# A change to a kernel

A Trainium2 kernel in raw Bass. Each change is traced through the code before it is run; then its result is given, and at the end why.

## The inputs

From the reference program:

~~~python
D_MODEL = 1024
BATCH = 1
SEQ = 256
DEPTH = 2
GRID_W = 64
CTX_LEN = 256
HEAD_DIM = 64
ATTN_WIDTH = D_MODEL // 2
N_Q_HEADS = ATTN_WIDTH // HEAD_DIM
N_KV_HEADS = 2
Q_GROUP = N_Q_HEADS // N_KV_HEADS
KV_WIDTH = N_KV_HEADS * HEAD_DIM
ATTN_SCALE = HEAD_DIM ** -0.5
Q_BLOCK = 128
ROPE_THETA = 10000.0
POOL_WINDOWS = (2, 4, 8, 16)
POOL_WIDTH = D_MODEL - ATTN_WIDTH
POOL_GROUP_DIM = POOL_WIDTH // len(POOL_WINDOWS)
IN_A_WIDTH = ATTN_WIDTH + 2 * KV_WIDTH + POOL_WIDTH
OUT_A_WIDTH = ATTN_WIDTH + POOL_WIDTH
CHUNK = 128
GMLP_WIDTH = D_MODEL
GMLP_GROUPS = 8
GMLP_GROUP_DIM = GMLP_WIDTH // GMLP_GROUPS
D_FF = 2816
N_MOD = 9
EPS = 1e-6
N_EVEN = (DEPTH + 1) // 2
N_ODD = DEPTH // 2
CHUNK_2 = 64
ROPE_BASE = 10000.0
RET_HEADS = 4
RET_DIM = 128
RET_VDIM = 128
ATT_HEADS = 8
ATT_DIM = 64
ATT_LEFT_CHUNKS = 8
REL_CLIP = 128
REL_SIZE = CHUNK_2 - 1 + REL_CLIP + 1
SB_HEADS = 16
SB_DIM = 64
SB_BLOCK = 128
N_EXPERTS = 16
N_GROUPS = 4
TOP_K = 2
D_EXPERT = 512
def setup_inputs(seed=0):
    out = dict(first_inputs(seed))
    for name, value in second_inputs(seed + 1).items():
        if name != "x":
            out[name + "_2"] = value
    return out
def setup_inputs(seed=0):
    import zlib
    import numpy as np
    out = dict(_drawn_inputs(seed))
    spreads = {}
    factors = {'qk_norm_g': 5.309,
     'norm1_g_2': 4.371,
     'att_q_norm_g_2': 5.34,
     'att_k_norm_g_2': 7.848,
     'att_rel_bias_2': 3.883}
    for name, (base, spread) in spreads.items():
        noise = np.random.default_rng([zlib.crc32(name.encode()), seed]).standard_normal(out[name].shape)
        drawn = base * np.exp(spread * noise) if base else spread * noise
        out[name] = __import__('jax').numpy.asarray(drawn.astype(out[name].dtype))
    for name, factor in factors.items():
        out[name] = (out[name] * factor).astype(out[name].dtype)
    return out
~~~

## The kernel

This version passes the check below. Parts that the changes do not touch are left out, as marked.

~~~python
from contextlib import ExitStack
import numpy as np
import concourse.bass as bass
from concourse import mybir
ALU = mybir.AluOpType
ACT = mybir.ActivationFunctionType
AX = mybir.AxisListType
F32 = mybir.dt.float32
F32R = mybir.dt.float32r
P = 128
D = 1024
KT = D // P
S = 256
TT = S // P
FF = 2816
FT = FF // P
# ... lines 17 to 21 left out
NE, NG, DE = 16, 4, 512
ET = DE // P
REL = 192
BIG = 1e30
UW = KT * 2 * P
CAP = 96
GROUP = 4
MOE_SLOTS = 5
MOE_ORDER = [(0, i) for i in range(4)]
# ... lines 31 to 33 left out
MOE_AT = {unit: _p for _p, unit in enumerate(MOE_ORDER)}
SLOTS = 4
# ... lines 36 to 185 left out
    before = np.concatenate([strict, np.ones((P, P)), strict], 1)
# ... lines 187 to 190 left out
        self.eng, self.sem, self.n = eng, sem, 0
# ... lines 192 to 215 left out
def program(nc, x_in, cols_in, tabs_in, pool_w_in, w_sp_in, b_sp_in, router_in, router_b_in, rel_in,
            mod_w, mod_dual, mod_rows, up_w, down_w, lin_w, moe_w, ext_dram, out):
    with ExitStack() as ctx:
        def sb(name, shape):
            return ctx.enter_context(nc.sbuf_tensor(name, shape, F32))
        def sem(name):
            return ctx.enter_context(nc.semaphore(name))
        def rounded(name, at, shape):
            return nc.alloc_sbuf_tensor_at(name, shape, F32R, offset=at)
# ... lines 225 to 229 left out
        X = sb("X", [P, KT, 2 * S])
# ... lines 231 to 233 left out
        H_LOW, H_HIGH = h_parts[:, :, 0:S], h_parts[:, :, S:2 * S]
        G_at = -(-nc.sbuf_base // 32) * 32
# ... lines 236 to 240 left out
        CB_at = -(-nc.sbuf_base // 32) * 32
# ... lines 242 to 245 left out
        pool_w = sb("pool_w", [P, 4, P])
# ... lines 247 to 266 left out
        PS = ctx.enter_context(nc.psum_tensor("PS", [P, 8, BANK], F32))
        full = [sem(f"weights_full{s}") for s in range(SLOTS)]
        moe_full = [sem(f"moe_full{s}") for s in range(MOE_SLOTS)]
        unit_done = sem("unit_done")
# ... lines 271 to 295 left out
            sem(n) for n in ("re_scores", "re_decayed", "re_out", "re_kept"))
        sb_scores, sb_z, sb_log, sb_l, sb_sums, sb_w, sb_a, sb_out, sb_kept = (
            sem(n) for n in ("sb_scores", "sb_z", "sb_log", "sb_l", "sb_sums", "sb_w", "sb_a", "sb_out", "sb_kept"))
        ro_psum, ro_scores, ro_masks, ro_ranks, ro_listed = (
            sem(n) for n in ("ro_psum", "ro_scores", "ro_masks", "ro_ranks", "ro_listed"))
        ht_psum, ht_ready, ht_low = sem("ht_psum"), sem("ht_ready"), sem("ht_low")
        w_high, w_low = sem("w_high"), sem("w_low")
# ... lines 303 to 311 stand in the diff
        hr_ready = sem("hr_ready")
        ld_cond, scales_ready = sem("ld_cond"), sem("scales_ready")
        h_high, h_low = sem("h_high"), sem("h_low")
        stored, eps_ready = sem("stored"), sem("eps_ready")
        def tab(name):
            return tabs[:, TAB[name]]
        def col(name):
# ... lines 319 to 337 left out
        GATED_LOW = rounded("GATED_LOW", G_at + gated_at * 4, [P, 6, S])
        GATED_HIGH = rounded("GATED_HIGH", G_at + (gated_at + 6 * S) * 4, [P, 6, S])
# ... lines 340 to 373 left out
        late_at = tabs_at + TAB["cos_axial"].start * 4
        assert TAB["band"].stop - TAB["cos_axial"].start >= GROUP * KT * CAP + D + TT * GROUP * CAP + 2 * S
        WIDE = GROUP * CAP
        H0 = nc.alloc_sbuf_tensor_at("H0", [P, KT, 2 * S], F32, offset=late_at)
        H0_LOW = rounded("H0_LOW", late_at, [P, KT, 2 * S])
        W0_HIGH = [rounded(f"W0_HIGH{i}", late_at + (KT * 2 * S + i * UW) * 4, [P, UW])[:, :] for i in range(2)]
        G0_HIGH0 = rounded("G0_HIGH0", late_at + (KT * 2 * S + 2 * UW) * 4, [P, 2 * S])
        assert late_at + (KT * 2 * S + 2 * UW + 2 * S) * 4 <= b_sp_at + 8 * P * 4
        sg_parts = rounded("sg_parts", SG_at, [P, 4, BANK])
        cat_parts = rounded("cat_parts", CAT_at, [P, 4, BANK])
# ... lines 384 to 389 left out
            return cat_parts[:, 3, :] if j == 21 else (h_parts if at < 8 else H0_LOW)[:, at % 8, :]
        def ffn_high(f, n):
            return W0_HIGH[n % 2] if f == 0 else FFN_HIGH[(FFN_BUFFER0[f] + n) % 4]
        def down_tiles(ap):
            return ap.rearrange("p (d t c) -> p t d c", t=2, d=KT)
        def down0_tiles(ap, v):
            n = len(DOWN0[v])
            return ap[:, 0:n * 4 * P].rearrange("p (d t c) -> p t d c", t=n, d=4)
        HTH = rounded("HTH", CAT_at, [P, TT, D])
        HTL = (rounded("HTL0", CB_at + KT * WIDE * 4, [P, D]), rounded("HTL1", late_at + KT * WIDE * 4, [P, D]))
        HXH = (rounded("HXH0", CB_at, [P, KT * WIDE]), rounded("HXH1", G_at, [P, KT * WIDE]))
        HXL = (rounded("HXL0", late_at, [P, KT * WIDE]), rounded("HXL1", G_at + KT * WIDE * 4, [P, KT * WIDE]))
        at = 2 * KT * WIDE
        W_FLAT = [rounded(f"W_HIGH{i}", G_at + (at + i * UW) * 4, [P, UW]) for i in range(2)]
        at += 2 * UW
        GXH, GXL = (rounded(name, G_at + (at + i * ET * CAP) * 4, [P, ET * CAP]) for i, name in enumerate(("GXH", "GXL")))
# ... lines 406 to 412 stand in the diff
        def w_high_tiles(i):
            return (W_FLAT[i % 3][:, :].rearrange("p (k c) -> p k c", k=KT) if i % 3 < 2 else H_HIGH)
        PLACE_W = small[:, 26:28]
        TURN = rounded("TURN", roots_at, [P, 400])
        TURN_W = rounded("TURN_W", roots_at + 400 * 4, [P, TT, NE, 2])
        def turn_side(e, t):
            first = (e % 2) * (P + 4) + (2 if t == 0 else 0)
# ... lines 420 to 440 left out
        def _(sp):
            def load(u, g, turns, count, width, src):
                if isinstance(count, int) and UNIT0["o_in"] <= count - 1 < UNIT0["o_in"] + SLOTS:
                    count = UNIT0["moe0"] + SLOTS + 1 + O_IN_TAKES[u % SLOTS]
                wait(sp, unit_done, count - SLOTS)
                dst = ring[:, u % SLOTS, 0:width]
                if len(src.shape) == 3:
                    dst = dst.rearrange("p (d n) -> p d n", d=src.shape[1])
                sp.dma_start(dst, src).then_inc(full[u % SLOTS], 16)
            def source(w, i):
                return w[bass.ds(i, 1)].rearrange("a p n -> p (a n)")
            def stream(name, n, w, first, width=UW, peel=0):
                u0 = UNIT0[name]
                repeat(sp, n, SLOTS, lambda g, s, i: load(u0 + s, g, 1, i + (u0 + 1), width,
                                                          source(w, i + first)), peel)
            def chunk_in(n):
# ... lines 457 to 459 left out
                def put(dst, src):
                    sp.dma_start(dst, src).then_inc(rows_full[n % 4], 16)
# ... lines 462 to 491 left out
            def moe(l):
                u0 = UNIT0[f"moe{l}"]
                for p, (e, i) in enumerate(MOE_ORDER):
                    free = u0 + p - MOE_SLOTS + 1 if p >= MOE_SLOTS else u0 - SLOTS + MOE_TAKES[moe_slot(l, p)] + 1
                    sp.wait_ge(unit_done, free)
                    sp.dma_start(moe_ring[:, moe_slot(l, p), :], moe_w[6 * (NE * l + e) + i])\
                        .then_inc(moe_full[moe_slot(l, p)], 16)
            def rest_pass(l):
                sems = rest[l]
                u0 = UNIT0[f"moe{l}"]
                sp.wait_ge(ro_listed, l + 1)
                with sp.If(sp.value_load(over[0:1, 0:1], min_val=0, max_val=1) > 0):
                    sp.wait_ge(unit_done, u0 + NE * 6)
# ... lines 505 to 526 left out
            for half in range(2):
                d = slice(4 * half, 4 * half + 4)
                sp.wait_ge(x_updated, UPDATES["moe1"] - 4 + 4 * half)
                sp.dma_start(out[:, d, :], X[:, d, 0:S]).then_inc(stored, 16)
            sp.wait_ge(stored, 32)
        @block.tensor
        def _(pe):
            mm, tr = pe.matmul, pe.transpose
            def arrived(u, g=0, turns=0):
                pe.wait_ge(full[u % SLOTS], g * (16 * turns) + landed(u))
            def mod_unit(i):
# ... lines 538 to 541 left out
                last.then_inc(unit_done, 1)
# ... lines 543 to 545 left out
            def first_mods():
                u0 = UNIT0["mod"]
# ... lines 548 to 580 left out
            def sums(f, i):
                for g in PLAN[f][i]["sums"]:
                    column_sums(g)
# ... lines 584 to 603 left out
            def up0():
                pe.wait_ge(mods_ready, 1)
                first = UNIT0["up0"]
                for i in range(FT):
                    pe.wait_ge(w_low, SPLIT0["up0"] + i + 1)
                    wait(pe, g_ready, i - 1)
                    high, low = by_tile(ffn_high(0, i)), by_tile(ring_low[:, (first + i) % SLOTS, 0:UW])
                    pairs = ((high, h_parts), (high, H0_LOW), (low, h_parts))
# ... lines 612 to 628 left out
            def down0():
                pe.wait_ge(g_ready, FT - 1)
                pe.wait_ge(rows_taken, 1)
                for v, tiles in enumerate(DOWN0):
                    half, final = v // 6, v % 6 == 5
                    pe.wait_ge(w_low, SPLIT0["down0"] + v + 1)
                    high = down0_tiles(W0_HIGH[(FT + v) % 2], v)
                    low = down0_tiles(ring_low[:, (UNIT0["down0"] + v) % SLOTS, :], v)
                    def products(t, d):
# ... lines 638 to 642 left out
                        pairs = ((high, g0_high(j)), (high, g_parts[:, j, :]), (low, g0_high(j)))
                        for i, (a, b) in enumerate(pairs):
                            last = mm(PS[:, DOWN0_BANK[4 * half + d], :], a[:, t, d, :], b,
                                      start=(v % 6 + t + i == 0), stop=(final and t == len(tiles) - 1 and i == 2),
                                      skip_group_check=True)
# ... lines 648 to 668 left out
            def ffn(f):
                norm_n, first = FFNS[f][0], UNIT0[f"ffn{f}"]
                for n, (kind, i) in enumerate(FFN_UNITS):
                    pe.wait_ge(w_low, SPLIT0[f"ffn{f}"] + n + 1)
                    high, low = ffn_high(f, n), ring_low[:, (first + n) % SLOTS, 0:UW]
                    if kind == "up":
                        pe.wait_ge(g_ready, FT * f + i - 1)
                        high, low = by_tile(high), by_tile(low)
                        pairs = ((high, H_HIGH), (high, H_LOW), (low, H_HIGH))
# ... lines 678 to 692 left out
                    else:
                        high, low = down_tiles(high), down_tiles(low)
                        def products(t, d):
# ... lines 696 to 698 left out
                            pairs = ((high, GATED_HIGH), (high, GATED_LOW), (low, GATED_HIGH))
                            for p, (a, b) in enumerate(pairs):
                                last = mm(PS[:, bank, half * S:(half + 1) * S], a[:, t, d, :], b[:, at, :],
                                          start=(j + p + half == 0), stop=(j == FT - 1 and p == 2),
                                          skip_group_check=True)
# ... lines 704 to 723 left out
            def in_pairs(name, i, high):
                slot_i = (UNIT0[name] + i) % SLOTS
                if name in SPLIT0:
                    low = by_tile(ring_low[:, slot_i, 0:UW])
                    return (high, H_HIGH), (high, H_LOW), (low, H_HIGH)
                return ((slot(slot_i), H[:, :, 0:S]),)
            def lead_products(name, n):
                pairs = in_pairs(name, 0, in_high(name, 0))
                for k in range(KT):
                    (h_split if name in SPLIT0 else h_arrived)(n, k)
                    for c in range(2):
                        for j, (w, h) in enumerate(pairs):
                            last = mm(PS[:, 0, c * S:(c + 1) * S], w[:, k, c * P:(c + 1) * P], h[:, k, :],
                                      start=(k + c + j == 0), stop=(k == KT - 1 and j == len(pairs) - 1),
                                      skip_group_check=True)
                return last
            def in_products(name, i, s, dst, weights_move, at):
                pairs = in_pairs(name, i, in_high(name, i))
# ... lines 742 to 774 left out
            def out_proj(name, n):
                u0 = UNIT0[name]
# ... lines 777 to 801 left out
            def attention(which, behind_two=None):
                first = 0 if which == "a" else 16
                for r in range(11):
# ... lines 805 to 835 left out
                    if r >= 3:
# ... lines 837 to 842 left out
                        for k in range(keys):
                            for half in range(2):
# ... lines 845 to 848 left out
                                last = mm(PS[64 * half:64 * half + 64, 6 + i % 2, t * P:(t + 1) * P], v,
                                          PT[:, half, k * P:(k + 1) * P], start=(k == 0), stop=(k == keys - 1),
                                          skip_group_check=True)
                        last.then_inc(at_out, 2)
            def mixer_a():
                u0 = UNIT0["a_in"]
# ... lines 855 to 972 left out
            def moe(l):
                u0, v0, e0 = UNIT0[f"moe{l}"], SPLIT0[f"moe{l}"], NE * l
# ... lines 975 to 1000 left out
                def gather(g, d, bank):
                    for t in range(TT):
                        low = HTL[t][:, d * P:(d + 1) * P]
# ... lines 1004 to 1006 left out
                def turn_list(e):
                    words = LIST[e // GROUP % 2][:, :, e % GROUP * CAP:(e % GROUP + 1) * CAP]
                    pe.wait_ge(place_ready, e0 + e + 1)
# ... lines 1010 to 1013 left out
                def scatter(e):
                    pe.wait_ge(mo_tready, e0 + e + 1)
                    for d in range(KT):
                        if d == 0 and e < NE - 1:
                            pe.wait_ge(mo_y, 2 * (e0 + e) + 2)
                        if d % 4 == 0 and e == NE - 1:
                            pe.wait_ge(mo_y, 2 * (e0 + e) + d // 4 + 1)
                        for i, y in enumerate((YGH, YGL)):
                            last = mm(PS[:, 4 + d // 2, (d % 2) * S:(d % 2 + 1) * S], y[0:CAP, d * P:(d + 1) * P],
                                      LIST_T[0:CAP, e % 2, :], start=(e == 0 and d % 2 == 0 and i == 0),
                                      stop=(e == NE - 1 and d % 2 == 1 and i == 1), skip_group_check=True)
# ... lines 1025 to 1027 left out
                for d in range(KT):
                    if d == 4:
                        pe.wait_ge(ht_low, 4 * (l + 1))
                    if d >= 3:
                        pe.wait_ge(mo_gathered, 32 * l + d - 2)
                    gather(0, d, d % 3)
                turn_list(0)
                def unit(e, i):
                    p = MOE_AT[e, i]
                    pe.wait_ge(w_low, v0 + p + 1)
# ... lines 1038 to 1044 stand in the diff
                        pe.wait_ge(w_low, v0 + p + 1)
# ... lines 1046 to 1078 stand in the diff
                        pe.wait_ge(mo_gathered, 32 * l + KT * (group + 1) + 2 * part + 2)
                    pe.wait_ge(mo_gtready, e0 + e + 1)
                    for h in range(2):
                        high, low = unit(e, 4 + h)
                        for n in range(2):
                            for f in range(2):
                                part_g = slice((2 * h + f) * CAP, (2 * h + f + 1) * CAP)
                                cut = slice(4 * f + 2 * n, 4 * f + 2 * n + 2)
                                for i, (x, w) in enumerate(((GXH, high), (GXH, low), (GXL, high))):
                                    last = mm(PS[0:CAP, n, :].rearrange("p (a c) -> p a c", a=2), x[:, part_g],
                                              w[:, cut, :], start=(h + f + i == 0),
                                              stop=(h + f + i == 4), skip_group_check=True)
                        last.then_inc(unit_done, 1)
                def down_last():
                    e = NE - 1
                    for _ in range(7):
                        mm(PS[:, 2, 0:P], tab("ident"), tab("ident"), start=True, stop=True)
                    pe.wait_ge(mo_gtready, e0 + e + 1)
                    units = [unit(e, 4 + h) for h in range(2)]
                    for n in range(2):
                        for h, (high, low) in enumerate(units):
                            for f in range(2):
                                part_g = slice((2 * h + f) * CAP, (2 * h + f + 1) * CAP)
                                cut = slice(4 * f + 2 * n, 4 * f + 2 * n + 2)
                                for i, (x, w) in enumerate(((GXH, high), (GXH, low), (GXL, high))):
                                    last = mm(PS[0:CAP, n, :].rearrange("p (a c) -> p a c", a=2), x[:, part_g],
                                              w[:, cut, :], start=(h + f + i == 0),
                                              stop=(h + f + i == 4), skip_group_check=True)
                            if n:
                                last.then_inc(unit_done, 1)
                        if n == 0:
                            last.then_inc(y_half, 1)
                for e in range(NE):
                    group, part = e // GROUP, e % GROUP
# ... lines 1113 to 1124 stand in the diff
                    if e:
                        scatter(e - 1)
                    if group + 1 < NE // GROUP:
                        if part == 0:
                            pe.wait_ge(mo_sel, 4 * l + group + 2)
# ... lines 1130 to 1136 stand in the diff
            def rest_pass(l, spilled):
                sems = rest[l]
                with pe.If(spilled > 0):
                    pe.wait_ge(mo_y, 2 * NE * (l + 1))
                    comb = work[:, 17, :].rearrange("p (t e) -> p t e", t=TT)
                    for t in range(TT):
                        last = tr(PS[0:NE, 1, t * P:(t + 1) * P], comb[:, t, :], tab("ident"))
                    last.then_inc(sems["tpsum"], 1)
                    pe.wait_ge(sems["t"], 1)
                    for e in range(NE):
                        if e % 2 == 0 and e >= 8:
                            pe.wait_ge(sems["b"], e // 2 - 3)
                        last = mm(PS[:, e // 2 % 4, (e % 2) * S:(e % 2 + 1) * S],
                                  tabs[0:NE, TAB["ident"]][:, e:e + 1].to_broadcast([NE, P]), combT,
# ... lines 1151 to 1154 left out
                    def body(g, s, e):
# ... lines 1156 to 1165 left out
                        for h in range(2):
# ... lines 1167 to 1169 left out
                            for f in range(2):
                                for d in range(KT):
                                    last = mm(PS[:, 4 + d // 2, (d % 2) * S:(d % 2 + 1) * S],
                                              ring[:, u % SLOTS, f * D + d * P:f * D + (d + 1) * P],
                                              G[:, 4 * s + 2 * h + f, 0:S], start=False, stop=False,
                                              skip_group_check=True)
# ... lines 1176 to 1194 left out
        def _(act):
# ... lines 1196 to 1200 left out
            def norm(n):
# ... lines 1202 to 1205 left out
                for d in range(KT):
                    if n:
                        act.wait_ge(x_updated, UPDATES[before] - (KT - 1 - d) * (N // S))
                    af(squares(n, d), X[:, d, 0:N], ACT.Square).then_inc(sq_ready, 1)
# ... lines 1210 to 1221 left out
                if n == 0:
                    for i in range(N_FIRST * 2):
                        if i == N_FIRST * 2 - 1:
                            split(0, 0)
                        act.wait_ge(unit_done, UNIT0["mod"] + 2 * i + 2)
                        af(MOD_ROWS[:, i * BANK:(i + 1) * BANK], PS[:, i, :], ACT.Copy).then_inc(mod_rows_kept, 1)
# ... lines 1228 to 1247 left out
            def split_in(name, i):
# ... lines 1249 to 1251 left out
                act.wait_ge(unit_done, u - 3 if early else max(UNIT0[name], u - 1))
                af(in_high(name, i), by_tile(ring[:, u % SLOTS, 0:UW]), ACT.Copy).then_inc(w_high, 1)
            def split(f, n):
                u = UNIT0[f"ffn{f}" if f else "up0"] + n
                act.wait_ge(full[u % SLOTS], landed(u))
                if f == 0 and n > 1:
                    act.wait_ge(unit_done, u - 1)
                if f:
                    act.wait_ge(unit_done, u - 3)
                width = UW if f or n < FT else len(DOWN0[n - FT]) * 4 * P
                af(ffn_high(f, n)[:, 0:width], ring[:, u % SLOTS, 0:width], ACT.Copy).then_inc(w_high, 1)
# ... lines 1263 to 1267 left out
            def g_split(tiles):
                for j in tiles:
                    if j == 16:
                        act.wait_ge(g_ready, FT)
                    af(g0_high(j), G[:, j, :], ACT.Copy).then_inc(g_high, 1)
            def up0():
                for i in range(FT):
# ... lines 1275 to 1278 left out
                    act.wait_ge(unit_done, UNIT0["up0"] + i + 1)
                    wait(act, g_ready, i - 3)
                    af(SG[:, i % 4, :], PS[:, 2 * (i % 2), :], ACT.Silu).then_inc(silu_ready, 1)
            def ffn(f):
                def gated_high(i):
                    act.wait_ge(g_ready, FT * f + i + 1)
                    af(GATED_HIGH[:, i % 6, :], GATED[:, i % 6, :], ACT.Copy).then_inc(g_high, 1)
# ... lines 1286 to 1305 left out
            def evacuate(name, tile, unit, dst, func=ACT.Copy, scale=1.0, reverse=False):
# ... lines 1307 to 1310 left out
                if reverse:
                    dst, src = (ap.rearrange("p (b n) -> p b n", n=P) for ap in (dst, src))
# ... lines 1313 to 1339 left out
            def attention(which):
                first = 0 if which == "a" else 16
                cat0 = 0 if which == "a" else 4
                for r in range(11):
# ... lines 1344 to 1352 left out
                    if 2 <= r <= 9:
                        q = r - 2
                        W = at_width(which, q % 2)
                        for half in range(2):
# ... lines 1357 to 1359 left out
                            af(PT[:, half, 0:W], PS[:, 4 + half, 0:W], ACT.Copy).then_inc(at_tready, 1)
                    if r >= 3 and (r - 3) % 2 == 1:
                        i = (r - 3) // 2
                        act.wait_ge(at_out, first + 4 * i + 4)
                        af(CAT[:, cat0 + i, :], PS[:, 6 + i % 2, 0:S], ACT.Copy).then_inc(at_kept, 1)
            def mixer_a():
# ... lines 1366 to 1380 left out
                for c in range(2):
                    af(A_POOLED[:, 2 * c:2 * c + 2, :], PS[:, 4 + c, :].rearrange("p (g n) -> p g n", g=2),
                       ACT.Copy).then_inc(pool_ready, 1)
# ... lines 1384 to 1394 left out
            def mixer_e():
# ... lines 1396 to 1405 left out
                for c in range(2):
                    act.wait_ge(re_out, 2 * c + 2)
                    af(E_T[:, c * BANK:(c + 1) * BANK], PS[:, 4 + c, :], ACT.Copy).then_inc(re_kept, 1)
# ... lines 1409 to 1412 left out
            def mixer_o():
# ... lines 1414 to 1417 left out
                for s in range(22):
# ... lines 1419 to 1433 left out
                    if s >= 6 and s % 2 == 0:
                        tile = (s - 6) // 2
                        act.wait_ge(sb_out, 2 * tile + 2)
                        af(CAT[:, tile, :], PS[:, 4 + tile % 2, 0:S], ACT.Copy).then_inc(sb_kept, 1)
            def moe(l):
                u0, e0 = UNIT0[f"moe{l}"], NE * l
# ... lines 1440 to 1446 left out
                def split(p):
                    if p >= 6 * NE:
                        return
                    act.wait_ge(moe_full[moe_slot(l, p)], moe_landed(l, p))
                    act.wait_ge(unit_done, u0 + p - 2 if p >= 3 else u0)
                    af(w_high_tiles(p), by_tile(moe_ring[:, moe_slot(l, p), :]), ACT.Copy).then_inc(w_high, 1)
                def gathered(g, d, bank):
                    act.wait_ge(mo_gpsum, 32 * l + KT * g + d + 1)
                    af(HXH[g % 2][:, d * WIDE:(d + 1) * WIDE], PS[:, bank, 0:WIDE], ACT.Copy).then_inc(mo_ghigh, 1)
                def listed(e):
                    act.wait_ge(mo_tpsum, e0 + e + 1)
                    rest_w = small[0:CAP, 28 + e % 2:29 + e % 2]
                    line(af(rest_w, PS[0:CAP, 3, P + 1:P + 2], ACT.Copy))
                    turned_list = PS[0:CAP, 3, 0:2 * (P + 2)].rearrange("p (t n) -> p t n", t=TT)[:, :, 0:P]
                    af(LIST_T[0:CAP, e % 2, :].rearrange("p (t n) -> p t n", t=TT), turned_list, ACT.Copy)
                    line.wait()
                    af(PLACE_W[0:CAP, e % 2:e % 2 + 1], PS[0:CAP, 3, P:P + 1], ACT.Identity, bias=rest_w)\
                        .then_inc(mo_tready, 1)
                def outputs(e):
                    act.wait_ge(mo_tready, e0 + e + 1)
                    for n in range(2):
                        if e == NE - 1 and n == 0:
                            act.wait_ge(y_half, l + 1)
                        else:
                            act.wait_ge(unit_done, u0 + MOE_AT[e, 5] + 1)
# ... lines 1472 to 1485 stand in the diff
                if l == 0:
                    for b in range(2):
                        af(TURN[:, b * (P + 4) + 2:b * (P + 4) + 2 + P], tab("ident"), ACT.Copy)
                for d in range(KT):
                    gathered(0, d, d % 3)
                listed(0)
                for e in range(NE):
                    group, part = e // GROUP, e % GROUP
# ... lines 1494 to 1496 left out
                    split(MOE_AT[e, 0] + 3)
                    gate(e, 1)
                    split(MOE_AT[e, 1] + 3)
                    if e:
                        split(MOE_AT[e - 1, 4] + 3)
                        listed(e)
                        outputs(e - 1)
                        split(MOE_AT[e - 1, 5] + 3)
# ... lines 1505 to 1518 left out
            def rest_pass(l, spilled):
                sems = rest[l]
                with act.If(spilled > 0):
                    act.wait_ge(sems["tpsum"], 1)
                    af(combT, PS[0:NE, 1, 0:S], ACT.Copy).then_inc(sems["t"], 1)
# ... lines 1524 to 1527 left out
                    def body(g, s, e):
                        for f in range(ET):
                            act.wait_ge(sems["unit"], e * 6 + (f + 1))
                            wait(act, sems["weighted"], e * 4 + (f - 3))
                            af(SG[:, f, 0:S], PS[:, f, 0:S], ACT.Silu).then_inc(sems["silu"], 1)
                    repeat(act, NE, 2, body, peel=1)
            act.dma_start(cols[:, :], cols_in).then_inc(ld_cols, 16)
            act.dma_start(X[:, :, :], x_in).then_inc(ld_first, 16)
            for dst, src in ((tabs[:, 0:EARLY], tabs_in[:, 0:EARLY]), (rel[:, :], rel_in),
                             (router_w[:, :, :], router_in), (router_b[:, :, :], router_b_in)):
                act.dma_start(dst, src).then_inc(ld_rest, 16)
# ... lines 1539 to 1542 left out
            af(cond[:, :, :].rearrange("p k c -> p (k c)"), col("c"), ACT.Silu).then_inc(cond_ready, 1)
            act.wait_ge(ld_cond, 64)
            af(cond_rows[:, :, :], cond_raw[:, :, :], ACT.Silu).then_inc(cond_ready, 1)
# ... lines 1546 to 1569 left out
        def _(pool):
# ... lines 1571 to 1577 left out
            pool.wait_ge(unit_done, UNIT0["a_in"])
            for dst, src in ((tabs[:, EARLY:NTABS], tabs_in[:, EARLY:NTABS]), (pool_w[:, :, :], pool_w_in),
                             (w_sp[:, :, :], w_sp_in), (b_sp[:, :, :], b_sp_in)):
                pool.dma_start(dst, src).then_inc(ld_late, 16)
# ... lines 1582 to 1586 left out
        def _(dve):
            line = Line(dve, dve_line)
            tt, ts, stt = dve.tensor_tensor, dve.tensor_scalar, dve.scalar_tensor_tensor
            def take_mods():
# ... lines 1591 to 1595 left out
                tt(M[:, 0:n, 1], src[:, :, 1], bias, ALU.add).then_inc(mods_ready, 1)
# ... lines 1597 to 1609 left out
            def norm0():
                for d in range(1, KT):
# ... lines 1612 to 1614 left out
                    tt(G[:, 0, :], G[:, 0, :], G[:, d, :], ALU.add).then_inc(sq_summed, 1)
# ... lines 1616 to 1623 left out
                for d in range(KT):
                    tt(H0[:, d, :], X[:, d, :], PS[:, 7, :], ALU.mult).then_inc(xn_ready, 1)
# ... lines 1626 to 1637 left out
                def low(d):
# ... lines 1639 to 1645 left out
            def norm(n):
# ... lines 1647 to 1650 left out
                def low(d):
# ... lines 1652 to 1670 left out
            def split(f, n):
                u = UNIT0[f"ffn{f}" if f else "up0"] + n
                dve.wait_ge(w_high, SPLIT0[f"ffn{f}" if f else "up0"] + n + 1)
                width = UW if f or n < FT else len(DOWN0[n - FT]) * 4 * P
                tt(ring_low[:, u % SLOTS, 0:width], ring[:, u % SLOTS, 0:width], ffn_high(f, n)[:, 0:width], ALU.subtract)\
                    .then_inc(w_low, 1)
# ... lines 1677 to 1864 left out
            def mixer_c():
# ... lines 1866 to 1869 left out
                for t in range(TT):
                    ts(C_V[:, t, :], C_V[:, t, :], small[:, 20 + t:21 + t], None, ALU.mult).then_inc(v_ready, 1)
# ... lines 1872 to 1879 left out
                dve.tensor_tensor(CAT[:, :, :], C_T[:, :, :], C_U[:, :, :], ALU.mult).then_inc(cat_ready, 1)
# ... lines 1881 to 1900 left out
            def mixer_o():
                split_in("o_in", range(1, 12))
                for s in range(18):
                    if s < 16:
# ... lines 1905 to 1907 left out
                        tt(o_work("z", s), PS[:, s % 2, 0:384], tab("after"), ALU.add).then_inc(sb_z, 1)
                    if 1 <= s <= 16:
                        h = s - 1
                        dve.wait_ge(sb_log, h + 1)
                        stt(out=o_work("l", h), in0=o_work("z", h), scalar=0.0, in1=o_work("l", h), op0=ALU.max,
                            op1=ALU.add).then_inc(sb_l, 1)
                    if s >= 2:
                        h = s - 2
                        dve.wait_ge(sb_sums, h + 1)
                        tt(o_work("z", h), o_work("z", h), PS[:, 2 + h % 2, 0:384], ALU.subtract).then_inc(sb_w, 1)
                add_out("o_out", 192, 2, 9)
            def route(l, lists):
# ... lines 1920 to 1954 left out
                tt(w(16), w(16), w(18), ALU.add).then_inc(ro_masks, 1)
                def turned_low(c):
                    n = slice((c % 2) * BANK, (c % 2 + 1) * BANK)
                    dve.wait_ge(ht_ready, 4 * l + c + 1)
                    tt(HTL[c // 2][:, n], PS[:, 4 + c, :], HTH[:, c // 2, n], ALU.subtract).then_inc(ht_low, 1)
# ... lines 1960 to 1975 left out
                tt(w(17), w(17), w(22), ALU.mult).then_inc(ro_listed, 1)
# ... lines 1977 to 1979 left out
            def moe(l):
                u0, v0, e0 = UNIT0[f"moe{l}"], SPLIT0[f"moe{l}"], NE * l
                def lists(g):
                    if g >= 2:
                        dve.wait_ge(mo_tpsum, e0 + GROUP * (g - 1))
# ... lines 1985 to 1992 left out
                def split(p):
                    if p >= 6 * NE:
                        return
                    dve.wait_ge(w_high, v0 + p + 1)
                    tt(by_tile(moe_low[:, moe_slot(l, p), :]), by_tile(moe_ring[:, moe_slot(l, p), :]), w_high_tiles(p),
                       ALU.subtract).then_inc(w_low, 1)
                def place(e):
                    if e0 + e >= 2:
                        dve.wait_ge(mo_tpsum, e0 + e - 1)
                    dve.tensor_copy(turn_weights(e), TURN_W[:, :, e, :]).then_inc(place_ready, 1)
                def gathered(g, d, bank):
                    dve.wait_ge(mo_ghigh, 32 * l + KT * g + d + 1)
                    w = slice(d * WIDE, (d + 1) * WIDE)
                    tt(HXL[g % 2][:, w], PS[:, bank, 0:WIDE], HXH[g % 2][:, w], ALU.subtract).then_inc(mo_gathered, 1)
                def outputs(e):
                    for n in range(2):
                        dve.wait_ge(mo_yhigh, 2 * (e0 + e) + n + 1)
# ... lines 2010 to 2025 stand in the diff
                for p in range(3):
# ... lines 2027 to 2051 stand in the diff
                    if part == 3:
                        split(MOE_AT[e, 3] + 3)
                turned(NE - 1)
                spilled = dve.value_load(over[0:1, 0:1], min_val=0, max_val=1)
                outputs(NE - 1)
                rest_pass(l, spilled)
                for d in range(KT):
                    if d % 2 == 0:
                        dve.wait_ge(y_psum, 4 * l + d // 2 + 1)
                    stt(out=X[:, d, 0:S], in0=PS[:, 4 + d // 2, (d % 2) * S:(d % 2 + 1) * S],
                        scalar=mod_col(144 + 48 * l, 5, d, 0), in1=X[:, d, 0:S], op0=ALU.mult, op1=ALU.add)\
# ... lines 2063 to 2065 left out
            def rest_pass(l, spilled):
                sems = rest[l]
                with dve.If(spilled > 0):
                    def body(g, s, e):
                        for f in range(ET):
                            dve.wait_ge(sems["silu"], e * 4 + (f + 1))
                            tt(SG[:, f, S:2 * S], SG[:, f, 0:S], row(CB, e), ALU.mult).then_inc(sems["weighted"], 1)
# ... lines 2073 to 2103 left out
def pairs_of(gate, up):
    m = gate.shape[-1]
    both = np.stack([gate, up], 1).reshape(KT, P, 2, m // P, P)
# ... lines 2107 to 2162 left out
~~~

## The check

Each version is built for the chip and then run in the instruction-level simulator with its race detector on. The run must end, and the outputs must be finite and agree with the reference within bounds. A version can fail by a data race, a semaphore race, a deadlock, NaN or inf, wrong values, a read of memory that it has not written, or a refusal by the build. The simulator fills memory that was never written with NaN and refuses most reads of bytes that still belong to an earlier tile.

## Change 1, to the kernel above

~~~diff
--- before.py
+++ after.py
@@ -303,9 +303,9 @@
         mo_sel, mo_gpsum, mo_ghigh, mo_gathered, mo_tpsum, mo_tready, mo_silu, mo_g = (
             sem(n) for n in ("mo_sel", "mo_gpsum", "mo_ghigh", "mo_gathered", "mo_tpsum", "mo_tready",
                              "mo_silu", "mo_g"))
-        place_ready = sem("place_ready")
-        mo_gtpsum, mo_gthigh, mo_gtready, mo_yhigh, mo_y = (
-            sem(n) for n in ("mo_gtpsum", "mo_gthigh", "mo_gtready", "mo_yhigh", "mo_y"))
+        place_ready, mo_sums = sem("place_ready"), sem("mo_sums")
+        mo_gthigh, mo_gtready, mo_yhigh, mo_y = (
+            sem(n) for n in ("mo_gthigh", "mo_gtready", "mo_yhigh", "mo_y"))
         y_psum, y_half = sem("y_psum"), sem("y_half")
         rest = [{n: sem(f"rest{l}_{n}") for n in ("full0", "full1", "full2", "full3", "unit", "tpsum", "t",
                                                   "bpsum", "b", "silu", "weighted", "g")} for l in range(2)]
@@ -406,7 +406,13 @@
         assert at + 2 * ET * CAP <= FT * 2 * S
         YGH, YGL = rounded("YGH", w_sp_at, [P, D]), rounded("YGL", b_sp_at, [P, D])
         sg_flat = SG[:, :, :].rearrange("p a b -> p (a b)")
-        GATE, GT = sg_flat[:, 0:DE], sg_flat[:, DE:2 * DE]
+        SUMS = pool_w[:, :, :].rearrange("p a b -> p (a b)")[:, 0:4 * CAP].rearrange("p (u c n) -> p u c n", u=2, c=2)
+        GT = sg_flat[:, 0:2 * ET * CAP].rearrange("p (e n) -> p e n", e=2)
+        pair_step = (late_at - CB_at) // 4
+        HX = (rounded("HX0", CB_at, [P, 2, pair_step]), rounded("HX1", G_at, [P, 2, KT * WIDE]))
+        def halves(f):
+            both = PS[:, 2 + f % 2, :].rearrange("p (c n) -> p c n", c=2)[:, :, 0:2 * CAP]
+            return both.rearrange("p c (a n) -> p c n a", a=2)
         list_at = (SG_at + 2 * DE * 4, late_at + (KT * WIDE + D) * 4)
         LIST = [rounded(f"LIST{i}", at, [P, TT, WIDE]) for i, at in enumerate(list_at)]
         LIST_T = rounded("LIST_T", list_at[1] + TT * WIDE * 4, [P, 2, S])
@@ -1038,7 +1044,7 @@
                     return w_high_tiles(p), by_tile(moe_low[:, moe_slot(l, p), :])
                 def gate_up(e, f):
                     group, part = e // GROUP, e % GROUP
-                    XH, XL = HXH[group % 2], HXL[group % 2]
+                    XH = HXH[group % 2]
                     p = MOE_AT[e, f]
                     high, low = w_high_tiles(p), by_tile(moe_low[:, moe_slot(l, p), :])
                     if p:
@@ -1046,33 +1052,34 @@
                     else:
                         pe.wait_ge(w_high, v0 + 1)
                     if 4 * (e0 + e) + f >= 2:
-                        pe.wait_ge(mo_g, 4 * (e0 + e) + f - 1)
+                        pe.wait_ge(mo_sums, 4 * (e0 + e) + f - 1)
                     if f == (3 if e else 1):
                         pe.wait_ge(mo_tready, e0 + e + 1)
-                    for k in range(KT):
-                        if part == 0 and f == 0 and k >= KT - 2:
+                    def slots(k):
+                        return slice(k * WIDE + part * CAP, k * WIDE + (part + 1) * CAP)
+                    def by_high(c, k):
+                        if part == 0 and f == 0 and c == 0 and k >= KT - 2:
                             pe.wait_ge(mo_gathered, 32 * l + KT * group + k + 1)
-                        x = slice(k * WIDE + part * CAP, k * WIDE + (part + 1) * CAP)
-                        pairs = ((XH, high), (XH, low), (XL, high)) if p else ((XH, high), (XL, high))
-                        for i, (a, w) in enumerate(pairs):
-                            last = mm(PS[0:CAP, 2 + f % 2, 0:S], a[:, x], w[:, k, :],
-                                      start=(k + i == 0), stop=(k + i == KT + 1), skip_group_check=True)
-                    if p == 0:
+                        dst = PS[:, 2 + f % 2, c * S:c * S + 2 * CAP].rearrange("p (a n) -> p a n", a=2)
+                        return mm(dst, high[:, k, c * P:(c + 1) * P], HX[group % 2][:, :, slots(k)], start=(k + c == 0),
+                                  stop=False, skip_group_check=True)
+                    def by_low(c, k):
+                        return mm(PS[:, 2 + f % 2, c * S:c * S + CAP], low[:, k, c * P:(c + 1) * P], XH[:, slots(k)],
+                                  start=False, stop=(k == KT - 1), skip_group_check=True)
+                    if p:
+                        for c in range(2):
+                            for k in range(KT):
+                                by_high(c, k)
+                                last = by_low(c, k)
+                    else:
+                        for c in range(2):
+                            for k in range(KT):
+                                by_high(c, k)
                         pe.wait_ge(w_low, v0 + 1)
-                        for k in range(KT):
-                            x = slice(k * WIDE, k * WIDE + CAP)
-                            last = mm(PS[0:CAP, 2, 0:S], XH[:, x], low[:, k, :], start=False, stop=(k == KT - 1),
-                                      skip_group_check=True)
+                        for c in range(2):
+                            for k in range(KT):
+                                last = by_low(c, k)
                     last.then_inc(unit_done, 1)
-                def turn_products(e):
-                    pe.wait_ge(mo_g, 4 * (e0 + e) + 4)
-                    group, part = e // GROUP, e % GROUP
-                    if group + 1 < NE // GROUP:
-                        pe.wait_ge(mo_gathered, 32 * l + KT * (group + 1) + 2 * part + 1)
-                    for f in range(ET):
-                        last = tr(PS[:, 0, f * CAP:(f + 1) * CAP], GT[0:CAP, f * P:(f + 1) * P],
-                                  tab("ident")[0:CAP, 0:CAP])
-                    last.then_inc(mo_gtpsum, 1)
                 def down_products(e):
                     group, part = e // GROUP, e % GROUP
                     if group + 1 < NE // GROUP:
@@ -1113,12 +1120,10 @@
                     if part == 0:
                         pe.wait_ge(mo_gathered, 32 * l + KT * (group + 1) - 2)
                     gate_up(e, 0)
-                    if e:
-                        turn_products(e - 1)
                     gate_up(e, 1)
                     if e:
                         down_products(e - 1)
-                        pe.wait_ge(mo_g, 4 * (e0 + e) + 2)
+                        pe.wait_ge(mo_sums, 4 * (e0 + e) + 2)
                         turn_list(e)
                     gate_up(e, 2)
                     gate_up(e, 3)
@@ -1130,7 +1135,6 @@
                         gather(group + 1, 2 * part, 0)
                         gather(group + 1, 2 * part + 1, 1)
                 spilled = pe.value_load(over[0:1, 0:1], min_val=0, max_val=1)
-                turn_products(NE - 1)
                 down_last()
                 rest_pass(l, spilled)
                 scatter(NE - 1)
@@ -1472,14 +1476,11 @@
                         af(YGH[0:CAP, n * BANK:(n + 1) * BANK], PS[0:CAP, n, :], ACT.Copy,
                            scale=PLACE_W[0:CAP, e % 2:e % 2 + 1]).then_inc(mo_yhigh, 1)
                 def gate(e, f):
-                    act.wait_ge(unit_done, u0 + MOE_AT[e, f] + 1)
-                    if 4 * (e0 + e) + f >= 4:
-                        act.wait_ge(mo_g, 4 * (e0 + e) + f - 3)
-                    af(GATE[0:CAP, f * P:(f + 1) * P], PS[0:CAP, 2 + f % 2, 0:P], ACT.Silu)\
-                        .then_inc(mo_silu, 1)
+                    act.wait_ge(mo_sums, 4 * (e0 + e) + f + 1)
+                    af(SUMS[:, f % 2, 0, :], SUMS[:, f % 2, 0, :], ACT.Silu).then_inc(mo_silu, 1)
                 def turned(e):
-                    act.wait_ge(mo_gtpsum, e0 + e + 1)
-                    af(GXH[:, :], PS[:, 0, 0:ET * CAP], ACT.Copy).then_inc(mo_gthigh, 1)
+                    act.wait_ge(mo_g, 4 * (e0 + e) + 4)
+                    af(GXH[:, :], GT[:, e % 2, :], ACT.Copy).then_inc(mo_gthigh, 1)
                 split(0)
                 split(1)
                 split(2)
@@ -2010,16 +2011,17 @@
                         w = slice(n * BANK, (n + 1) * BANK)
                         stt(out=YGL[0:CAP, w], in0=PS[0:CAP, n, :], scalar=PLACE_W[0:CAP, e % 2:e % 2 + 1],
                             in1=YGH[0:CAP, w], op0=ALU.mult, op1=ALU.subtract).then_inc(mo_y, 1)
+                def sums(e, f):
+                    dve.wait_ge(unit_done, u0 + MOE_AT[e, f] + 1)
+                    dve.tensor_reduce(SUMS[:, f % 2, :, :], halves(f), AX.X, ALU.add).then_inc(mo_sums, 1)
                 def gated(e, f):
                     dve.wait_ge(mo_silu, 4 * (e0 + e) + f + 1)
-                    w = slice(f * P, (f + 1) * P)
-                    if f == 0 and e0 + e:
-                        dve.wait_ge(mo_gtpsum, e0 + e)
-                    tt(GT[0:CAP, w], GATE[0:CAP, w], PS[0:CAP, 2 + f % 2, P:2 * P], ALU.mult)\
+                    tt(GT[:, e % 2, f * CAP:(f + 1) * CAP], SUMS[:, f % 2, 0, :], SUMS[:, f % 2, 1, :], ALU.mult)\
                         .then_inc(mo_g, 1)
                 def turned(e):
                     dve.wait_ge(mo_gthigh, e0 + e + 1)
-                    tt(GXL[:, :], PS[:, 0, 0:ET * CAP], GXH[:, :], ALU.subtract).then_inc(mo_gtready, 1)
+                    dve.wait_ge(mo_g, 4 * (e0 + e) + 4)
+                    tt(GXL[:, :], GT[:, e % 2, :], GXH[:, :], ALU.subtract).then_inc(mo_gtready, 1)
                 place(0)
                 for d in range(KT):
                     gathered(0, d, d % 3)
@@ -2027,25 +2029,29 @@
                     split(p)
                 for e in range(NE):
                     group, part = e // GROUP, e % GROUP
-                    gated(e, 0)
+                    sums(e, 0)
                     if e:
                         turned(e - 1)
                     split(MOE_AT[e, 0] + 3)
+                    gated(e, 0)
                     if e + 1 < NE:
                         place(e + 1)
+                    sums(e, 1)
+                    split(MOE_AT[e, 1] + 3)
                     gated(e, 1)
-                    split(MOE_AT[e, 1] + 3)
                     if e:
                         split(MOE_AT[e - 1, 4] + 3)
                         outputs(e - 1)
                         split(MOE_AT[e - 1, 5] + 3)
                     if part == 0 and group + 1 < NE // GROUP:
                         lists(group + 1)
+                    sums(e, 2)
+                    split(MOE_AT[e, 2] + 3)
                     gated(e, 2)
-                    split(MOE_AT[e, 2] + 3)
-                    gated(e, 3)
+                    sums(e, 3)
                     if part < 3:
                         split(MOE_AT[e, 3] + 3)
+                    gated(e, 3)
                     if group + 1 < NE // GROUP:
                         gathered(group + 1, 2 * part, 0)
                         gathered(group + 1, 2 * part + 1, 1)
~~~

### Trace

1. Hunks in order.
- Semaphores: `mo_gtpsum` goes and `mo_sums` comes, so the count is unchanged.
- Buffers: `SUMS` is 384 words of `pool_w`. `GT` is words 0:768 of SG. `HX0` and `HX1` are paired views. `halves(f)` views PSUM bank 2 + f%2.
- `gate_up`: weights become stationary, [HXH | HXL] moves, and the wait is on `mo_sums`.
- `turn_products` is removed, with its waits on `mo_g` and `mo_gathered`.
- PE loop: both calls are gone, and the wait before `turn_list` is on `mo_sums`.
- ACT: `gate` works in SUMS, and `turned` reads GT.
- DVE: `sums` is new, while `gated` and `turned` read SBUF. The loop is reordered.

2. Shapes. `dst` is [128, 2, 96] at columns c*256 to c*256+191. The moving operand is `HX[group % 2][:, :, slots(k)]`, also [128, 2, 96], and the stationary operand is 128 columns. Output is 192 columns in one bank. `halves` gives [P, 2, 96, 2], and the reduce over X gives [P, 2, 96], the shape of `SUMS[:, f % 2, :, :]`. GT tile f holds 96 columns with channels on partitions, the layout the transposes used to give GXH. The shapes close.

3. Accumulation. `start=(k + c == 0)` fires once per unit. The Trainium skill (PSUM) says it clears the bits of the whole bank on the written quadrants, so c=1 overwrites at k=0 and then adds. `by_low` for c, k=0 follows `by_high` for the same columns. The sum is high·XH + low·XH + high·XL, as before. Values close.

4. Addresses. HX0 plane 1 starts at CB_at + pair_step*4 = late_at, where HXL0 stands. HX1 plane 1 starts at G_at + KT*WIDE*4, where HXL1 stands. Those bytes are written as F32R by ACT `gathered` and DVE `gathered`, though under HXH/HXL names. Whether the builder minds the name is not printed. The total extent of HX0 cannot be formed. GT ends at word 768 and LIST0 begins at 1024, so there is no overlap.

5. Is `pool_w` free? Its load is issued after `unit_done` reaches `UNIT0["a_in"]`. The pooled outputs are evacuated in ACT `mixer_a`, before moe0. The PE lines that read it are left out. YGH and YGL already reuse the neighbouring w_sp and b_sp in the MoE. Nothing printed conflicts.

6. SUMS ordering. `sums(e,f)` brings `mo_sums` to 4(e0+e)+f+1. ACT waits for exactly that, applies Silu in place and raises `mo_silu`. `gated` waits on it, so the SUMS read is ordered through ACT. `sums(e,2)` overwrites half 0 after `gated(e,1)`, which waited for ACT `gate(e,1)` and so for `sums(e,1)`, issued behind `gated(e,0)`. This closes.

7. GT and GXH. `gated(e,0)` overwrites GT[e%2], last read for e-2. ACT's read there was ordered by `dve.wait_ge(mo_gthigh, ...)` in DVE `turned(e-2)`. For GXH: may ACT `turned(e-1)` overwrite it while `down_products(e-2)` reads? It waits for `mo_g` 4(e0+e-1)+4, hence for `sums(e-1,3)`, hence for the unit_done of (e-1,3). PE issues that unit after down(e-2), and the TensorE page says matmuls complete in program order. This closes.

8. Deadlock, trip e=1. PE gate_up(1,0) has idx 4 and waits for mo_sums 3, which is sums(0,2). gate_up(1,1) waits for 4, sums(0,3). DVE runs sums(1,0), turned(0), split, gated(1,0), place(2), sums(1,1). turned(0) needs ACT turned(0), which needs mo_g 4 from trip 0. gated(1,0) needs Silu, which needs only sums(1,0). PE down(0) needs mo_gtready 1, already reachable. PE then waits for mo_sums 6, from sums(1,1), whose own wait is for unit (1,1). The ACT lines around gate(e,0) are left out, but either order of gate and turned runs. No cycle shows.

9. Bank 3 against the list turn: PE waits for mo_sums 4(e0+e)+2, so sums(e,1) has read bank 3. gate_up(e,3) waits for `mo_tready`, so ACT has read the list. Closed.

10. Banks 0 and 1. The removed `turn_products` carried a `mo_gathered` wait for bank 0. `down_products` still waits for 2*part+2, which covers both gathers. The previous outputs are covered by scatter's `mo_y` wait. In group 3 no gather occurs. Closed. For bank 2 at entry, gather(0,5,2) is covered by the `mo_gathered` wait of 6. The waits for 7 and 8 at c=0, k=6 and 7 cover the last slots.

11. Bank 2 in `down_last`. Its first act is seven times `mm(PS[:, 2, 0:P], tab("ident"), tab("ident"), ...)`, before `pe.wait_ge(mo_gtready, e0 + e + 1)`. Formerly `turn_products(NE - 1)` stood just ahead and waited for `mo_g` 4(e0+15)+4, thus for every bank 2 reader. What orders it now? For l=0, e=15 the reader of bank 2 is `sums(15,2)`: a tensor_reduce over columns 0:192 and 256:448, bringing `mo_sums` to 63.

12. The PE waits after unit (15,2), one by one.
- gate_up(15,3) has idx 63 and waits for mo_sums 62, which is sums(15,1).
- Its w_low wait is for p = MOE_AT[15,3]. That split is `split(MOE_AT[14,4] + 3)`, taking the unit order the splits imply, and DVE issues it before sums(15,2).
- `mo_tready` comes from ACT's listed(15), which does not depend on sums(15,2).
- scatter(14) waits for mo_y 2*14+2 = 30, from DVE outputs(14), also before sums(15,2).
- group + 1 < 4 is false, so there is no gather wait. Then come `value_load` and `down_last`.

None reaches mo_sums 63 or anything later on DVE.

13. Could matmul order help? sums(15,2) waits for unit_done of (15,2), which orders PE before the read, not the read before PE's later write. gate_up(15,3) and scatter(14) take time, but time is not a semaphore. The write to columns 0:128 and the DVE read share bytes, bank and quadrants. The Trainium skill (PSUM) says such an overlap of TensorE and VectorE is a collision and must be guarded by semaphore. The suspicion stands, and l=1 repeats it.

14. Ranking. The unordered pair at the end of moe0 exists on every schedule as a missing order, though a run may space the two accesses apart. The alias name of HX and the unseen `pool_w` readers are only possibilities. The new arithmetic itself looks right. The forecast is a race on PSUM bank 2 between the identity matmuls of `down_last` and `sums(15, 2)`.

Verdict before the run: it fails with a data race (chance of passing: 9 in 100).

### Result

The version read memory that it had not written, or went out of bounds.

~~~text
RuntimeError: Attempt to read data for sbuf tensor HX0_82 (id: 64) accessed memory that's potentially conflicting with
  - HXH0_72 (line 224, 
~~~

## Trying a fix

The message, cut after "line 224", refuses a read through HX0_82 because its bytes conflict with HXH0_72. ACT `gathered` writes plane 0 as HXH0, and DVE `gathered` writes plane 1 as HXL0; `by_high` then reads both as HX0, which has written none of them. Step 4 left this question open; the added `HX = (...)` line set it off. HX1 has the same slip against HXH1 and HXL1. Writers and readers must share one tensor, and only HX spans both planes, so HXH and HXL must become its planes. Separately, steps 11 to 13 hold: the identity matmuls of `down_last` lost their order after `sums(15, 2)` with `turn_products`; a wait for `mo_sums` at 4(e0+15)+3 restores it.

~~~diff
--- before.py
+++ after.py
@@ -398,6 +398,4 @@
         HTH = rounded("HTH", CAT_at, [P, TT, D])
         HTL = (rounded("HTL0", CB_at + KT * WIDE * 4, [P, D]), rounded("HTL1", late_at + KT * WIDE * 4, [P, D]))
-        HXH = (rounded("HXH0", CB_at, [P, KT * WIDE]), rounded("HXH1", G_at, [P, KT * WIDE]))
-        HXL = (rounded("HXL0", late_at, [P, KT * WIDE]), rounded("HXL1", G_at + KT * WIDE * 4, [P, KT * WIDE]))
         at = 2 * KT * WIDE
         W_FLAT = [rounded(f"W_HIGH{i}", G_at + (at + i * UW) * 4, [P, UW]) for i in range(2)]
@@ -411,4 +409,5 @@
         pair_step = (late_at - CB_at) // 4
         HX = (rounded("HX0", CB_at, [P, 2, pair_step]), rounded("HX1", G_at, [P, 2, KT * WIDE]))
+        HXH, HXL = ([pair[:, c, 0:KT * WIDE] for pair in HX] for c in range(2))
         def halves(f):
             both = PS[:, 2 + f % 2, :].rearrange("p (c n) -> p c n", c=2)[:, :, 0:2 * CAP]
@@ -1099,4 +1098,5 @@
                 def down_last():
                     e = NE - 1
+                    pe.wait_ge(mo_sums, 4 * (e0 + e) + 3)
                     for _ in range(7):
                         mm(PS[:, 2, 0:P], tab("ident"), tab("ident"), start=True, stop=True)
~~~

Both `gathered` functions now write the tensors that `by_high` and `by_low` read, at unchanged addresses. The new wait needs `sums(15, 2)`, which depends only on matmuls already issued, so it adds no cycle. The remaining risk is HX0's wide declared extent, which covers HTL0 and other tensors between its planes: ownership judged by extent instead of bytes would refuse reads again. SG and LIST0 already share a range piecewise, which favours bytes. Chance of passing: 77 in 100.

The patched version passed the check.

The run confirms both changes together; neither was tested alone, and the patched version was not run on a chip. The first only gives the same bytes one owner. The second cures the lost order with the lowest sufficient count. "Depends only on matmuls already issued" is false: DVE `outputs(14)`, ahead of `sums(15, 2)`, also waits for ACT's `mo_yhigh`. Moving the identity matmuls below the `mo_gtready` wait would also order them.

## Why change 1 failed

The rule comes from the section "The check": the simulator refuses most reads of bytes that still belong to an earlier tile. Before the change the matmuls read `HXH` and `HXL`, the names that `gathered` wrote.

On this point only the checker objects. The bytes and the F32R type are the same, and the code orders the data: ACT raises `mo_ghigh`, DVE waits for it and raises `mo_gathered`, and PE waits for that. The chip was not run.

The second rule is the Trainium skill's (PSUM): accesses of TensorE and VectorE to one bank and quadrant need a semaphore between them. The removed `turn_products(NE - 1)` supplied it through `mo_g`.

The trace in hindsight. Step 4 went wrong. It found that the bytes "are written as F32R by ACT `gathered` and DVE `gathered`, though under HXH/HXL names", then left it with "Whether the builder minds the name is not printed". The section "The check" states the simulator's refusal. Comparing the writers' names with `HX[group % 2]` in `by_high` settled it, and that read comes in the first unit of moe0. Step 14 then ranked it as a mere possibility below a fault met only at the last expert, and so forecast a data race instead of the refused read.

That second fault, steps 11 to 13, stands by count on the printed lines: before `down_last` PE has waited only for `mo_sums` 62. The last lines of `scatter` and most of `MOE_ORDER` are left out. The patched version waits for `4 * (e0 + e) + 3`, which is 63 in moe0, the count that `sums(15, 2)` brings. No run shows whether the failing version would have been stopped there.

To carry over. When a change reads existing bytes through a new `alloc_sbuf_tensor_at` name, check that the last write of each byte it reads goes through that same tensor or a slice of it. Equal addresses and correct semaphores do not satisfy this simulator. When a change removes a step, check which later accesses relied on its waits.
